# Normalised block of gated linear recurrence, sparse attention and output projection

A Trainium2 kernel in Tile, and a series of changes to it. Each change is traced through the code, then its result is given.

The kernel normalises 1024 rows of `x`, transposes them into a high and a low float32r part (`hT_h`, `hT_l`), and `mm3` forms a product from three matmuls. Four `lru` generators and `compress` are interleaved in the order of `ORD`; each `lru` makes a causal convolution, two gates and a scan, and stores its rows to `yb` in DRAM. `attention` then runs two head groups while `fill` advances the side work, and `gated`, `merge` and a last loop form the output. Matmuls run on TensorE, table functions on ScalarE, and elementwise work on VectorE and GpSimd. Tiles of one tag share slots (nine of `t`; in PSUM four `ps_s`, two `ps_t`, one `ps_o`, one `ps_f`), and waits are derived from the tile accesses.

## The inputs

The reference program's inputs, by name, type and shape:

~~~text
x: float32 [1, 1024, 1024]
norm_gain: float32 [1024]
w_in: float32 [1024, 4888]
q_norm_gain: float32 [64]
k_norm_gain: float32 [3, 64]
cmp_pe: float32 [2, 32, 64]
cmp_w1: float32 [2, 2048, 256]
cmp_b1: float32 [2, 256]
cmp_w2: float32 [2, 256, 64]
rel_bias: float32 [32, 8]
conv_w: float32 [4, 512]
conv_b: float32 [512]
lru_wa: float32 [8, 64, 64]
lru_ba: float32 [512]
lru_wx: float32 [8, 64, 64]
lru_bx: float32 [512]
lru_lambda: float32 [512]
w_proj_a: float32 [512, 1024]
w_proj_b: float32 [512, 1024]
w_out: float32 [1024, 1024]
~~~

## The kernel

This version passes the check below. Parts that the changes do not touch are left out, as marked.

~~~python
import itertools
from contextlib import ExitStack, contextmanager
import numpy as np
import concourse.bass as bass
import concourse.tile as tile
from concourse import mybir
from concourse.masks import make_identity
FT = mybir.dt.float32
FR = mybir.dt.float32r
AF = mybir.ActivationFunctionType
OP = mybir.AluOpType
AX = mybir.AxisListType
PSUM = bass.MemoryType.PSUM
DRAM = bass.MemoryType.DRAM
S = 1024
DM = 1024
NT = S // 128
NH = 8
HD = 64
EPS = 1e-6
NEG = -1e30
NF = 383
NB = 71
SMALL = (("gain", 8), ("kgain", 192), ("qgain", 64), ("w4", 128), ("lru_p", 32), ("cb1", 4), ("pe", 32))
NSMALL = sum(w for _, w in SMALL)
NROW = NF + 16 * NB
WTOK = 1048
NTILE = 9
NEV = 3
EARLY = 12
PB = (4, 2, 1, 2)
QB = ((0, 1, 0, 1, 0), (0, 1, 0, 1, 0))
FB = (0.5, 0.0, 0.5, 0.0, 0.3, 0, 0.7, 0.3, 0, 1.2, 0, 0.4, 0.0, 0.0, 0.2, 0, 0.4, 0, 0, 0.3, 0.3, 0.2, 0.8, 0, 0.4, 0, 0.2, 1.0, 1.5, 2.3, 0.3, 1.1)
BE = 1
SO = (1, 1)
FK = (0.76, 0.9, 0.55, 0.83, 0.85, 0.72, 0.76, 0.57, 0.97, 0.83, 1.48, 0.92, 1.82, 0.98, 4.13, 0.51, 1.1, 1.05, 0.77, 1.39, 1.4, 0.25, 0.33, 1.21, 1.1, 0.31, 2.28, 0.52, 1.99, 0.43, 2.43, 2.51)
F_Q = 9.66
QE = 0x77
RW = 1
LE = 1
IE = 0
ORD = "0c1c0c2c1c323"
YE = 0
JE = 15
UE = 15
C0 = 0
CE = 1
OFF = {(2, 1): 2560, (1, 1): 1536, (1, 0): 2560, (0, 1): 3584}
NPL = 3
XW = 5
PF = 1
NE = 15
FW = 256
LOWP = 0
KEEPP = 1
UPE = 0
DQ = 1
DO = 0
NSQ = 2
NEO = 1
NEP = 1
F_MIN = 1.0
LAT = 14.0
LOOK = 13
F_PREP = 1.24
F_JOB = 1.16
F_LEAD = 3.13
UH = 600
def f(ap):
    return ap.bitcast(FT)
def fr(ap):
    return ap.bitcast(FR)
def build(tc, A, out, dbg=None):
    with ExitStack() as ctx:
        _build(ctx, tc, A, out, dbg)
def _build(ctx, tc, A, out, dbg):
    nc = tc.nc
    dbg = dbg or {}
    V, C, G, T = nc.vector, nc.scalar, nc.gpsimd, nc.tensor
    EN = (G, V)
    dma = nc.sync.dma_start
    def dst(o, i):
        (dma, nc.gpsimd.dma_start, nc.scalar.dma_start)[DQ if tail else 0](o, i)
    def pool(name, bufs=1, space=None):
        st = ctx.enter_context(ExitStack())
        kw = {"space": space} if space else {}
        return st, st.enter_context(tc.tile_pool(name=name, bufs=bufs, **kw))
    _, K = pool("const")
    _, ST = pool("stream")
    _, PS = pool("psum", 1, PSUM)
    _, DR = pool("dram", 1, DRAM)
    @contextmanager
    def urgent(by):
        tc.cur_priority -= by
        yield
        tc.cur_priority += by
    def ps(name, bufs):
        return PS.tile([128, 512], FT, name=name, bufs=bufs)
    def ps_s():
        return ps("ps_s", PB[0])
    def ps_t():
        return ps("ps_t", PB[1])
    def ps_o():
        return ps("ps_o", PB[2])
    def ps_f(most):
        if tail:
            return next(tail[0])()[:, 0:most]
        return (ps("ps_f", PF) if PF else ps_s())[:, 0:min(most, FW)]
    def ps_5():
        return next(early)()
    def rotation():
        n = PB[0] + PF
        return itertools.cycle([(lambda: ps("ps_f", PF)) if k * PF // n != (k + 1) * PF // n else ps_s for k in range(n)])
    early = rotation()
    def ta(dt=FT):
        return K.tile([128, S], dt, name="t", bufs=NTILE)
    tail = []
    def te():
        if tail:
            return next(tail[1])
        return K.tile([128, 512], FT, name="ev", bufs=NEV)
    def te2(tag):
        return K.tile([128, 512], FT, name=tag, bufs={"eo": NEO, "ep": NEP}[tag])
    def t_st():
        return K.tile([128, 512], FT, name="st", bufs=4)
    def t_l(h, k):
        return K.tile([128, 4096], FR, name=("big_l0", "big_l1")[h]).rearrange("p (k n) -> p k n", k=k)
    def p_slc():
        return K.tile([128, 4 * WTOK], FT, name="p_slc", bufs=1)
    def p_win():
        return K.tile([128, 2560], FT, name="p_win", bufs=1)
    def mm3(o, lh, ll, rh, rl, first, last):
        T.matmul(o, lh, rh, start=first, stop=False)
        T.matmul(o, lh, rl, start=False, stop=False)
        T.matmul(o, ll, rh, start=False, stop=last)
    def wload(raw_ap):
        raw = ST.tile([128, WTOK], FT, name="w_raw", bufs=2)[:, :raw_ap.shape[-1]]
        dma(raw, raw_ap)
        return raw
    def wsplit(raw, k, into=None, E=None):
        if into is None:
            into = [ST.tile([128, WTOK], FR, name=n, bufs=2)[:, :raw.shape[-1]] for n in ("w_hi", "w_lo")]
        hi, lo = into
        C.activation(hi, raw, AF.Copy)
        (E or (V if tail else G)).tensor_tensor(out=lo, in0=raw, in1=f(hi), op=OP.subtract)
        return [x.rearrange("p (k n) -> p k n", k=k) for x in (hi, lo)]
    def wtile(raw_ap, k, into=None, E=None):
        return wsplit(wload(raw_ap), k, into, E)
    def rsq(o, ss, eps, p, w):
        G.tensor_scalar(out=o, in0=ss, scalar1=1.0, scalar2=eps, op0=OP.mult, op1=OP.add)
        G.tensor_tensor(out=o, in0=o, in1=nhalf[0:p, 0:w], op=OP.pow)
    ident_r = K.tile([128, 128], FR, name="ident_r")
    junk = p_win()
    ident = junk[:, 2 * S:2 * S + 128]
    make_identity(nc, ident)
    G.tensor_copy(ident_r, ident)
    ident = f(ident_r)
    small = K.tile([128, NSMALL], FT, name="small")
    part = {}
    c0 = 0
    for n_, w in SMALL:
        part[n_] = small[:, c0:c0 + w]
        c0 += w
    gain = part["gain"]
    hT_h = K.tile([128, 8, S], FR, name="big_h")
    hT_l = [t_l(h, 8) for h in range(2)]
    nhalf = K.tile([128, 8], FT, name="nhalf")
    V.memset(nhalf, -0.5)
    ssq = K.tile([128, 8], FT, name="ssq")
    rstd = K.tile([128, 8], FT, name="rstd")
    xt = [ta() for _ in range(NT)]
    for tb in range(4):
        dma(xt[tb], A["x"][tb * 128:(tb + 1) * 128, :])
    first = [wload(A["w_in"][0])]
    dma(small, A["small"])
    for tb in range(4, 8):
        dma(xt[tb], A["x"][tb * 128:(tb + 1) * 128, :])
        if tb == XW:
            first.append(wload(A["w_in"][1]))
    def chunk_half(o, wh, wl, half):
        t = slice(half * 512, (half + 1) * 512)
        for kc in range(8):
            mm3(o, wh[:, kc], wl[:, kc], hT_h[:, kc, t], hT_l[half][:, kc], kc == 0, kc == 7)
    pre = {0: [], 1: []}
    w01 = []
    for half in range(2):
        xs = xt[half * 4:half * 4 + 4]
        for b in range(4):
            tb = half * 4 + b
            C.activation(junk[:, (b % 2) * S:(b % 2 + 1) * S], xs[b], AF.Square, scale=DM ** -0.5,
                         accum_out=ssq[:, tb:tb + 1])
            rsq(rstd[:, tb:tb + 1], ssq[:, tb:tb + 1], EPS, 128, 1)
            V.tensor_scalar(out=xs[b], in0=xs[b], scalar1=rstd[:, tb:tb + 1], scalar2=None, op0=OP.mult)
        for kc in range(8):
            pt = (ps_t, ps_t, ps_o)[SO[half] and kc % 3]()
            for b in range(4):
                T.transpose(pt[:, b * 128:(b + 1) * 128], xs[b][:, kc * 128:(kc + 1) * 128], ident)
            hh = hT_h[:, kc, half * 512:(half + 1) * 512]
            last_c = C.activation(hh, pt, AF.Copy, scale=gain[:, kc:kc + 1]).ins
            last_v = V.scalar_tensor_tensor(out=hT_l[half][:, kc], in0=pt,
                                   scalar=gain[:, kc:kc + 1], in1=f(hh), op0=OP.mult, op1=OP.subtract).ins
        for c in range(2):
            if not half:
                w01.append(wsplit(first[c], 8, None, EN[(CE >> c) & 1]))
            pre[c].append(ps_5())
            chunk_half(pre[c][half], *w01[c], half)
    kcT = K.tile([128, 2, 2, 64], FR, name="kcT")
    vcc = K.tile([128, 2, 2, 64], FR, name="vcc")
    with tc.issue_after(last_v):
        V.tensor_scalar(out=part["kgain"], in0=part["kgain"], scalar1=HD ** 0.5, scalar2=None, op0=OP.mult)
    kgain = part["kgain"].rearrange("p (b d) -> p b d", b=3)
    gq = part["qgain"]
    w4 = part["w4"]
    cbias = K.tile([128, NH, 64], FT, name="cbias")
    bg = K.tile([128, 2, NT, 12], FT, name="bg")
    def chunk(c):
        E = EN[(CE >> c) & 1]
        if c in pre:
            return pre.pop(c)
        wh, wl = wtile(A["w_in"][c], 8, None, E)
        s = []
        for half in range(2):
            s.append(ps_5())
            chunk_half(s[half], wh, wl, half)
        return s
    rows_t = DR.tile([NH, NROW], FT, name="rows")
    rows = rows_t[:, :]
    rel = K.tile([32, NH], FT, name="rel")
    dma(rel, A["rel"])
    for c0 in range(0, NROW, 512):
        w = min(512, NROW - c0)
        hn = ta()
        hot, neg = hn[0:32, :w], hn[0:NH, 512:512 + w]
        dma(hot, A["hot"][:, c0:c0 + w])
        dma(neg, A["neg"][:, c0:c0 + w])
        o = ps_o()
        T.matmul(o[0:NH, :w], rel, hot, start=True, stop=True)
        V.tensor_tensor(out=neg, in0=o[0:NH, :w], in1=neg, op=OP.add)
        dma(rows_t[:, c0:c0 + w], neg)
    lp = part["lru_p"].rearrange("p (a n) -> p a n", n=4)
    conv_w, conv_b, ba, bx, lam = lp[:, 0:4, :], lp[:, 4, :], lp[:, 5, :], lp[:, 6, :], lp[:, 7, :]
    vw = lambda t: t.rearrange("p (w n e) -> p w n e", w=2, n=4)
    gw_raw = vw(ta())
    gw = K.tile([128, 2, S], FR, name="bias")
    gw_h, gw_l = vw(gw[:, 0]), vw(gw[:, 1])
    G.memset(gw_raw, 0.0)
    for b in range(2):
        r = slice(b * 64, (b + 1) * 64)
        dma(gw_raw[r, :, :, r], A["lru_w"][r])
    with tc.issue_after(last_c), tc.issue_after(last_v):
        C.activation(gw_h, gw_raw, AF.Copy)
        V.tensor_tensor(out=gw_l, in0=gw_raw, in1=f(gw_h), op=OP.subtract)
        cb1 = part["cb1"].rearrange("p (j h) -> p j h", j=2)
        cb1h = K.tile([128, 2, 2], FT, name="cb1h")
        V.tensor_scalar(out=cb1h, in0=cb1, scalar1=0.5, scalar2=None, op0=OP.mult)
        pe = part["pe"].rearrange("p (j l) -> p j l", j=2)
        y = K.tile([128, 8, 4], FT, name="spt")
        V.tensor_scalar(out=y[:, 0], in0=lam, scalar1=-1.0, scalar2=None, op0=OP.mult)
        V.tensor_tensor(out=y[:, 1], in0=lam, in1=y[:, 0], op=OP.min)
        C.activation(y[:, 2], y[:, 1], AF.Exp)
        V.tensor_scalar(out=y[:, 3], in0=y[:, 2], scalar1=2.0, scalar2=None, op0=OP.add)
        V.reciprocal(y[:, 3], y[:, 3])
        V.tensor_tensor(out=y[:, 3], in0=y[:, 3], in1=y[:, 2], op=OP.mult)
        V.tensor_tensor(out=y[:, 4], in0=y[:, 3], in1=y[:, 3], op=OP.mult)
        V.memset(y[:, 5], 1.0 / 19)
        for n in (17, 15, 13, 11, 9, 7, 5, 3, 1):
            V.tensor_tensor(out=y[:, 5], in0=y[:, 5], in1=y[:, 4], op=OP.mult)
            V.tensor_scalar(out=y[:, 5], in0=y[:, 5], scalar1=1.0 / n, scalar2=None, op0=OP.add)
        V.tensor_tensor(out=y[:, 5], in0=y[:, 5], in1=y[:, 3], op=OP.mult)
        V.tensor_scalar(out=y[:, 6], in0=y[:, 0], scalar1=0.0, scalar2=0.5, op0=OP.max, op1=OP.mult)
        V.tensor_tensor(out=y[:, 5], in0=y[:, 5], in1=y[:, 6], op=OP.add)
        m4sp = K.tile([128, 4], FT, name="m4sp")
        V.tensor_scalar(out=m4sp, in0=y[:, 5], scalar1=-8.0, scalar2=None, op0=OP.mult)
        m8sp = K.tile([128, 4], FT, name="m8sp")
        V.tensor_scalar(out=m8sp, in0=m4sp, scalar1=2.0, scalar2=None, op0=OP.mult)
    yb = DR.tile([4, 128, S], FT, name="yb")
    si = K.tile([128, 2, 64 + S], FT, name="kTs", bufs=1)
    def lru(n):
        s = chunk(2 * n)
        u = ta()
        for half in range(2):
            C.activation(u[:, half * 512:(half + 1) * 512], s[half], AF.Copy)
        uc = ta()
        if C0:
            C.activation(uc, u, AF.Identity, scale=conv_w[:, 3, n:n + 1], bias=conv_b[:, n:n + 1])
        else:
            V.tensor_scalar(out=uc, in0=u, scalar1=conv_w[:, 3, n:n + 1],
                            scalar2=conv_b[:, n:n + 1], op0=OP.mult, op1=OP.add)
        for k in range(3):
            V.scalar_tensor_tensor(out=uc[:, 3 - k:], in0=u[:, 0:S - 3 + k], scalar=conv_w[:, k, n:n + 1],
                                   in1=uc[:, 3 - k:], op0=OP.mult, op1=OP.add)
        uh, ul = ta(FR), ta(FR)
        C.activation(uh, uc, AF.Copy)
        EN[UE >> n & 1].tensor_tensor(out=ul, in0=uc, in1=f(uh), op=OP.subtract)
        s = chunk(2 * n + 1)
        sg, i = si[:, n % 2, :S], ta()
        for half in range(2):
            t = slice(half * 512, (half + 1) * 512)
            C.activation(sg[:, t], s[half], AF.Tanh, scale=0.5)
            V.scalar_tensor_tensor(out=sg[:, t], in0=sg[:, t], scalar=1.0, in1=s[half], op0=OP.add, op1=OP.mult)
        yield
        r = u
        for w, b_, g_ in ((1, bx, i), (0, ba, r)):
            for half in range(2):
                s = ps_t()
                t = slice(half * 512, (half + 1) * 512)
                mm3(s, gw_h[:, w, n], gw_l[:, w, n], uh[:, t], ul[:, t], True, True)
                C.activation(g_[:, t], s, AF.Sigmoid, bias=b_[:, n:n + 1])
        halves = [slice(0, 512), slice(512, S)]
        for t in halves:
            EN[IE].tensor_tensor(out=i[:, t], in0=i[:, t], in1=uc[:, t], op=OP.mult)
        sc = m4sp[:, n:n + 1]
        a, q = ta(), ta()
        C.activation(a, r, AF.Tanh, scale=sc)
        C.activation(r, r, AF.Exp, scale=m8sp[:, n:n + 1])
        C.activation(q, a, AF.Sqrt, scale=-0.25)
        for k, t in enumerate(halves):
            V.scalar_tensor_tensor(out=q[:, t], in0=r[:, t], scalar=1.0, in1=q[:, t], op0=OP.add, op1=OP.mult)
            V.scalar_tensor_tensor(out=a[:, t], in0=r[:, t], scalar=1.0, in1=a[:, t], op0=OP.add, op1=OP.mult)
            EN[LE].tensor_scalar(out=a[:, t], in0=a[:, t], scalar1=1.0, scalar2=None, op0=OP.add)
            EN[JE >> n & 1].tensor_tensor(out=i[:, t], in0=i[:, t], in1=q[:, t], op=OP.mult)
            V.tensor_tensor_scan(out=i[:, t], data0=a[:, t], data1=i[:, t], initial=i[:, 511:512] if k else 0.0,
                                 op0=OP.mult, op1=OP.add)
            EN[YE >> n & 1].tensor_tensor(out=q[:, t], in0=i[:, t], in1=sg[:, t], op=OP.mult)
        dma(yb[n], q)
        yield
    def compress():
        big, dup = p_slc(), p_win()
        kv = [big[:, j * S:(j + 1) * S] for j in range(2)]
        for j in range(2):
            s = chunk(8 + j)
            for half in range(2):
                C.activation(kv[j][:, half * 512:(half + 1) * 512], s[half], AF.Copy)
        yield
        for j in range(2):
# ... lines 336 to 338 left out
            for g in range(2):
# ... lines 340 to 342 left out
                for b in range(2):
                    dv = d.rearrange("p (c l s) -> p c l s", l=8, s=2)
                    V.tensor_tensor(out=flat[b][:, :, g, 0:63].rearrange("p l c -> p c l"),
                                    in0=dv[:, b:b + 63, :, 0],
                                    in1=pe[:, j, None, b * 8:(b + 1) * 8].to_broadcast([128, 63, 8]), op=OP.add)
            w1 = []
            for q in range(8):
                t = te() if q % 2 else K.tile([128, 512], FT, name=("ph", "pl")[q // 2 % 2], bufs=(2, NPL)[q // 2 % 2])
# ... lines 351 to 355 left out
            for l in range(16):
                for hf in range(2):
                    T.matmul(s[hf][:, 0:128], w1[l // 2][:, l % 2, hf * 128:(hf + 1) * 128],
                             flat[l // 8][:, l % 8], start=(l == 0), stop=(l == 15))
            hs = ta()
            cw2 = hs[:, 768:896].rearrange("p (h d) -> p h d", h=2)
            dma(cw2, A["cw2"][j])
            hid, sg = [hs[:, o:o + 256].rearrange("p (h c) -> p h c", h=2) for o in (0, 256)]
            for hf in range(2):
                z = s[hf][:, 0:128]
                with urgent(UH):
                    C.activation(sg[:, hf], z, AF.Tanh, scale=0.5, bias=cb1h[:, j, hf:hf + 1])
                    V.tensor_scalar(out=hid[:, hf], in0=z, scalar1=cb1[:, j, hf:hf + 1], scalar2=None, op0=OP.add)
                    V.scalar_tensor_tensor(out=hid[:, hf], in0=sg[:, hf], scalar=1.0, in1=hid[:, hf],
                                           op0=OP.add, op1=OP.mult)
            o = ps_t()
            for g in range(2):
                for hf in range(2):
                    T.matmul(o[0:64, g * 64:(g + 1) * 64], hid[:, hf, g * 64:(g + 1) * 64], cw2[:, hf],
                             start=(hf == 0), stop=(hf == 1))
            ov = o[0:64, 0:128].rearrange("p (g d) -> p g d", g=2)
            if j == 0:
                kq = hs[0:64, 512:640].rearrange("p (g d) -> p g d", g=2)
                ss = hs[0:64, 640:642]
                for g in range(2):
                    C.activation(kq[:, g], ov[:, g], AF.Square, accum_out=ss[:, g:g + 1])
                rsq(ss, ss, 4 * HD * EPS, 64, 2)
                V.tensor_tensor(out=kq, in0=ov, in1=ss[:, :, None].to_broadcast([64, 2, 64]), op=OP.mult)
                V.tensor_tensor(out=kq, in0=kq, in1=kgain[0:64, None, 0, :].to_broadcast([64, 2, 64]), op=OP.mult)
                st = ta(FR)[0:64, 0:512].rearrange("p (g l a d) -> p g l a d", g=2, l=2, a=2)
                C.activation(st[:, :, 0], kq[:, :, None, :].to_broadcast([64, 2, 2, 64]), AF.Copy)
                V.tensor_tensor(out=st[:, :, 1], in0=kq[:, :, None, :].to_broadcast([64, 2, 2, 64]),
                                in1=f(st[:, :, 0]), op=OP.subtract)
                pt = ps_t()
                for g in range(2):
                    for hl in range(2):
                        T.transpose(fr(pt[:, (g * 2 + hl) * 64:(g * 2 + hl + 1) * 64]),
                                    st[:, g, hl].rearrange("p a d -> p (a d)"), ident_r[0:64, 0:64])
                C.activation(kcT, pt[:, 0:256].rearrange("p (g l c) -> p g l c", g=2, l=2), AF.Copy)
            else:
                for r in (slice(0, 64), slice(64, 128)):
                    C.activation(vcc[r, :, 0], ov, AF.Copy, scale=0.5)
                    V.scalar_tensor_tensor(out=vcc[r, :, 1], in0=ov, scalar=0.5, in1=f(vcc[r, :, 0]),
                                           op0=OP.mult, op1=OP.subtract)
            yield
    parts = {"0": lru(0), "1": lru(1), "2": lru(2), "3": lru(3), "c": compress()}
    for k in ORD:
        next(parts[k])
    bias = K.tile([128, NH, 256], FT, name="bias")
    for q in range(2):
        raw = ta().rearrange("p (h j) -> p h j", h=4)
        dma(raw, bass.AP(tensor=rows.tensor, offset=rows.offset + 4 * q * NROW, ap=[[1, 128], [NROW, 4], [1, 256]]))
        V.tensor_copy(bias[:, q * 4:(q + 1) * 4], raw[:, :, ::-1])
    raw = ta()[:, 0:512].rearrange("p (h j) -> p h j", h=8)
    for h in range(NH):
        dma(raw[:, h], bass.AP(tensor=rows.tensor, offset=rows.offset + h * NROW + NF,
                               ap=[[1, 8], [NB, 16], [1, 64]]))
    V.tensor_copy(cbias, raw[:, :, ::-1])
    qT = [ta(FR) for _ in range(4)]
    kTs = K.tile([128, 2, 64 + S], FR, name="kTs", bufs=1)
    kT = [[kTs[:, hl, 64:] for hl in range(2)], [ta(FR) for _ in range(2)]]
    vv = [ta(FR).rearrange("p (t a d) -> p t a d", t=8, a=2) for _ in range(2)]
    qkv1 = DR.tile([NT, 128, 512], FT, name="qkv1")
    def qkv(g):
        big = fr(p_slc())
        raw = [wload(A["w_tok"][g, k]) for k in range(2)]
        if RW >> g & 1:
            win = p_win()
            for k in range(2):
                raw.append(win[:, k * WTOK:(k + 1) * WTOK])
                dma(raw[2 + k], A["w_tok"][g, 2 + k])
        ws = []
        for k in range(4):
            into = [big[:, c * WTOK:(c + 1) * WTOK] for c in (2 * k - 4, 2 * k - 3)] if k > 1 else None
            if k == len(raw):
                raw.append(wload(A["w_tok"][g, k]))
            ws.append(wsplit(raw[k], 2, into, EN[(QE >> (4 * g + k)) & 1]))
        for tb in range(NT - 1, -1, -1):
            o = [ps_5(), ps_5()]
            t = slice(tb * 128, (tb + 1) * 128)
            tl = slice(tb % 4 * 128, (tb % 4 + 1) * 128)
            for kc in range(8):
                wh, wl = ws[kc // 2]
                for j in range(2):
                    c = slice(j * 262, (j + 1) * 262)
                    mm3(o[j][:, 0:262], hT_h[:, kc, t], hT_l[tb // 4][:, kc, tl], wh[:, kc % 2, c], wl[:, kc % 2, c],
                        kc == 0, kc == 7)
                if kc < 7:
                    yield 0.655
            e = te()
            with urgent(UPE if g else 0):
                C.activation(e[:, 0:262], o[0][:, 0:262], AF.Copy)
                C.activation(e[:, 262:512], o[1][:, 0:250], AF.Copy)
                (V.tensor_copy if BE else C.copy)(bg[:, g, tb], o[1][:, 250:262])
            if g:
                dma(qkv1[tb], e)
            else:
                preps.append(prep(0, tb, e))
                todo.add(tb)
            yield 0.655
        C.activation(bg[:, g], bg[:, g], AF.Tanh, scale=0.5)
        V.tensor_scalar(out=bg[:, g], in0=bg[:, g], scalar1=0.5, scalar2=0.5, op0=OP.mult, op1=OP.add)
    preps = []
    todo = set()
    def prep_stage():
        if preps:
            try:
                next(preps[0])
            except StopIteration:
                preps.pop(0)
    def prep(g, tb, e=None):
        if e is None:
            e = te2("ep")
            dma(e, qkv1[tb])
            yield
        tk = slice(tb * 128, (tb + 1) * 128)
        ev = e[:, 0:384].rearrange("p (n d) -> p n d", n=6)
        sq = K.tile([128, 6, 64], FT, name="sq", bufs=NSQ)
        C.activation(sq, ev, AF.Square)
        ss = K.tile([128, 6], FT, name="ss", bufs=2)
# ... lines 476 to 482 left out
        st = K.tile([128, 4, 2, 64], FR, name="st", bufs=4)
        C.activation(st[:, :, 0], sq[:, 0:4], AF.Copy)
        V.tensor_tensor(out=st[:, :, 1], in0=sq[:, 0:4], in1=f(st[:, :, 0]), op=OP.subtract)
        s2 = K.tile([128, 2, 2, 2, 64], FR, name="st", bufs=4)
# ... lines 487 to 511 left out
    ga = DR.tile([8, 128, S], FT, name="ga")
    gb = DR.tile([8, 128, S], FT, name="gb")
    gn = DR.tile([4, 128, S], FT, name="gn")
    yo = DR.tile([NH, 64, S], FT, name="yo")
    mb = DR.tile([8, 128, S], FT, name="mb")
    room = {}
    def scores(g, i, br, st):
# ... lines 519 to 531 left out
        if not br:
            pc = K.tile([128, 4, 64], FT, name="pc", bufs=1)
            mc = K.tile([128, 4, 4], FT, name="mxc", bufs=2)
# ... lines 535 to 539 left out
        def job(h):
            hh = g * 4 + h
            mx = K.tile([128, 12], FT, name="mx", bufs=6)
# ... lines 543 to 594 left out
    def tr(p, c0):
        pt = ps_t()
        for h in range(4):
            ins = T.transpose(pt[:, h * 128:(h + 1) * 128], p[h][:, c0:c0 + 128], ident)
        marks.append(ins.ins)
        ph = K.tile([128, 512], FR, name="ph", bufs=2)
        pl = K.tile([128, 512], FR, name="pl", bufs=NPL)
        C.activation(ph, pt, AF.Copy)
        V.tensor_tensor(out=pl, in0=pt, in1=f(ph), op=OP.subtract)
        return ph, pl
    def tr_c(pc):
        pt = ps_t()
        for q in range(2):
            ins = T.transpose(pt[:, q * 128:(q + 1) * 128], pc[:, 2 * q:2 * q + 2].rearrange("p h c -> p (h c)"), ident)
        marks.append(ins.ins)
        ph = K.tile([128, 512], FR, name="ph", bufs=2)
        pv_ = ph.rearrange("p (q h t) -> p q h t", q=2, h=2)
        for h in range(2):
            src = pt[64 * h:64 * h + 64, 0:256].rearrange("p (q t) -> p q t", q=2)
            C.activation(pv_[0:64, :, h], src, AF.Copy)
            V.tensor_tensor(out=pv_[64:128, :, h], in0=src, in1=f(pv_[0:64, :, h]), op=OP.subtract)
        return ph
    def pv(o, pp, v, first):
        vf = v.rearrange("p a d -> p (a d)")
        T.matmul(o, vf, pp[0], start=first, stop=False)
        T.matmul(o, vf, pp[1], start=False, stop=False)
    def pv_c(o, ph, v):
        T.matmul(o, v.rearrange("p a d -> p (a d)"), ph, start=False, stop=True)
    def finish(g, i, o):
        e = te2("eo")[0:64]
        C.activation(e, o[0:64], AF.Copy)
        V.tensor_tensor(out=e, in0=o[64:128], in1=e, op=OP.add)
        dma(yo[4 * g:4 * g + 4, :, i * 128:(i + 1) * 128].rearrange("h d t -> d h t"),
            e.rearrange("d (h t) -> d h t", h=4))
        finished.add((g, i))
        if g == 0:
            preps.append(prep(1, i))
            todo.add(i)
    def units(g):
        for i in range(NT - 1, -1, -1):
            st = {}
            def acc(i=i, st=st):
                if "o" not in st:
                    st["o"] = ps_o()
                return st["o"]
            def step(p, kb, b0, br, acc=acc):
                pp = tr(p, (kb - b0) * 128)
                return lambda: pv(acc(), pp, vv[br][:, kb], br == 1 and kb == b0)
            def last(i=i, st=st, acc=acc):
                ph = tr_c(st["pc"])
                def go():
                    pv_c(acc(), ph, vcc[:, g])
                    finish(g, i, st["o"])
                return go
            for br in (1, 0):
                b0 = max(0, i - 4) if br else 0
                def jobs(i=i, br=br, st=st):
                    st[br], js = scores(g, i, br, st)
                    return js
# ... lines 654 to 658 left out
    mT = {}
    def gated(half, y1):
        tk = slice(half * 512, (half + 1) * 512)
        ya = []
        for kc in range(4):
            yt, gt = te(), t_st()
            dma(yt, yo[2 * kc:2 * kc + 2, :, tk].rearrange("h d t -> (h d) t"))
            dma(gt, gn[kc, :, tk])
            V.scalar_tensor_tensor(out=yt, in0=yt, scalar=0.5, in1=gt, op0=OP.mult, op1=OP.mult)
            C.activation(gt, gt, AF.Tanh, scale=0.5)
            V.scalar_tensor_tensor(out=yt, in0=gt, scalar=1.0, in1=yt, op0=OP.add, op1=OP.mult)
            y2 = y1[:, kc] if y1 is not None else ta(FR)
            C.activation(y2[:, 0:512], yt, AF.Copy)
            V.tensor_tensor(out=y2[:, 512:], in0=yt, in1=f(y2[:, 0:512]), op=OP.subtract)
            ya.append(y2)
        return ya
    def merge(half, pa, m1, ya=None):
        tk = slice(half * 512, (half + 1) * 512)
        for m in range(8):
            if half and m == 1:
                gated_y[0] = gated(0, None)
            gt, bt = te(), t_st()
            dma(gt, ga[m, :, tk])
            dma(bt, mb[m, :, tk])
            wh, wl = pa[m // 2]
            c = slice((m % 2) * 128, (m % 2 + 1) * 128)
            q = 0
            while q < 512:
                s = ps_f(512 - q)
                w = s.shape[-1]
                for kc in range(4):
                    mm3(s, wh[:, kc, c], wl[:, kc, c], ya[kc][:, q:q + w], ya[kc][:, 512 + q:512 + q + w],
                        kc == 0, kc == 3)
                    if kc < 3:
                        yield w * 0.00126
                tq = slice(q, q + w)
                with urgent(UPE):
                    V.scalar_tensor_tensor(out=gt[:, tq], in0=gt[:, tq], scalar=1.0, in1=s, op0=OP.add, op1=OP.mult)
                q += w
                if q < 512:
                    yield w * 0.00126
            (V if tail else G).tensor_tensor(out=gt, in0=gt, in1=bt, op=OP.add)
            mt = m1[:, m] if m1 is not None else ta(FR)
            C.activation(mt[:, 0:512], gt, AF.Copy, scale=0.5)
            V.scalar_tensor_tensor(out=mt[:, 512:], in0=gt, scalar=0.5, in1=f(mt[:, 0:512]),
                                   op0=OP.mult, op1=OP.subtract)
            mT[half, m] = mt
            yield w * 0.00126
    def side_work():
# ... lines 708 to 712 left out
        def more():
            c = len(ws)
            if c < len(src):
                ws[c] = wsplit(raw.pop(0), src[c][1])
            if c + 2 < len(src):
                raw.append(wload(src[c + 2][0]))
# ... lines 719 to 791 left out
        for t in range(4):
            into = None if t < 2 else [d2[1][:, 2 * t - 4], d2[1][:, 2 * t - 3]]
            pa.append(wtile(A["w_pa"][t], 4, into))
        while (1, 4) not in finished:
            yield 0.0
        yield from merge(1, pa, K.tile([128, 8, S], FR, name="big_h"), gated_y.get(1) or gated(1, d2[0]))
# ... lines 798 to 801 left out
    pa = []
    gated_y = {}
    finished = set()
    marks = []
    side = itertools.chain(qkv1_, side_work())
    owed = [0.0]
    def fill(us):
        owed[0] += us
        while owed[0] > 0:
            p0 = tc.cur_priority
            tc.cur_priority = p0 + LOWP
            if LOOK and len(marks) >= LOOK:
                with tc.issue_after(marks[-LOOK]):
                    d = next(side, None)
            else:
                d = next(side, None)
            tc.cur_priority = p0 + (tc.cur_priority - p0 - LOWP if KEEPP else 0)
            if not d:
                owed[0] = 0.0
                return
            owed[0] -= d
    def attention():
        late = []
        def drain():
            if late:
                late.pop(0)()
        def prepare(*tbs):
            while any(x in tbs for x in todo):
                prep_stage()
                fill(F_PREP)
# ... lines 832 to 838 left out
        for j in seq[0][1]():
            j()
            fill(F_Q)
        for k, (g, jobs, steps) in enumerate(seq):
            if k == n:
                drain()
# ... lines 845 to 861 left out
            if k > 1:
                fill(FB[k])
            for q, st in enumerate(steps):
                pvk = st()
                js = [more[j] for j in range(len(more)) if at[j] == q]
                for j in js:
                    j()
                    fill(per / len(js))
                if not js:
                    fill(per)
                drain()
                late.append(pvk)
                prep_stage()
        drain()
        wo0.extend(out_weights(0))
        r1 = K.tile([128, 4, 512], FT, name="bias")
        r2 = K.tile([128, 2, 64 + S], FT, name="kTs", bufs=1)
        ring = [r1[:, k] for k in range(4)] + [r2[:, a, c:c + 512] for a in range(2) for c in (0, 512)]
        ring += [K.tile([128, 512], FT, name="ev", bufs=NEV) for _ in range(NEV)]
        tail.extend([itertools.cycle([lambda: ps("ps_f", PF)] + [ps_s] * PB[0]), itertools.cycle(ring)])
        if not pa:
            gated_y[1] = gated(1, None)
        for _ in side:
            pass
        for _ in merge(0, pa, None, gated_y[0]):
            pass
    def out_weights(nh):
        if nh == 0:
            ws, ww = fr(p_slc()), fr(p_win())
            wo = [(w[:, k * 1024:k * 1024 + 512], w[:, k * 1024 + 512:(k + 1) * 1024])
                  for w, n_ in ((ws, 4), (ww, 2)) for k in range(n_)]
            wo += [[K.tile([128, 512], FR, name=n_, bufs={"ph": 2, "pl": NPL}[n_]) for n_ in ("ph", "pl")] for _ in range(2)]
# ... lines 894 to 896 left out
        for kp in range(4):
            raw = wload(A["w_out"][nh, kp])
            for k in range(2):
                r = raw[:, k * 512:(k + 1) * 512]
                wh, wl = wo[2 * kp + k]
                C.activation(wh, r, AF.Copy)
                V.tensor_tensor(out=wl, in0=r, in1=f(wh), op=OP.subtract)
        return wo
    wo0 = []
    if True:
        attention()
    if True:
        for nh in range(2):
            c = slice(nh * 512, (nh + 1) * 512)
            wo = wo0 if nh == 0 else out_weights(1)
            for tb in (4, 5, 6, 7, 0, 1, 2, 3):
                t = slice(tb * 128, (tb + 1) * 128)
                xt = te2(("eo", "ep")[tb % 2]) if tb % 4 < 2 else te()
                dma(xt, A["x"][t, c])
                s = ps_t()
                w = 512 if (nh, tb) != (1, 3) else 256
                for c0 in range(0, 512, w):
                    d = slice(c0, c0 + w)
                    if c0:
                        s = ps_s()
                    for kc in range(8):
                        mt = mT[tb // 4, kc]
                        th = slice((tb % 4) * 128, (tb % 4 + 1) * 128)
                        tl = slice(512 + (tb % 4) * 128, 512 + (tb % 4 + 1) * 128)
                        mm3(s[:, d], mt[:, th], mt[:, tl], wo[kc][0][:, d], wo[kc][1][:, d], kc == 0, kc == 7)
                    V.tensor_tensor(out=xt[:, d], in0=s[:, d], in1=xt[:, d], op=OP.add)
                    (dma, nc.gpsimd.dma_start, nc.scalar.dma_start)[DO](out[t, nh * 512 + c0:nh * 512 + c0 + w], xt[:, d])
    if "yo" in dbg:
        dma(dbg["yo"], yo)
# ... lines 931 to 944 left out
def layout(I):
# ... lines 946 to 949 left out
    def rng(a, n):
        return list(range(a, a + n))
# ... lines 952 to 955 left out
    L = {"x": c(I["x"][0])}
# ... lines 957 to 963 left out
    L["gain"] = c(I["norm_gain"].reshape(8, 128).T)
    v4 = lambda a: a.reshape(-1, 4, 128).transpose(2, 0, 1)
    L["lru_p"] = c(np.concatenate([v4(I["conv_w"]), v4(I["conv_b"]), v4(I["lru_ba"]), v4(I["lru_bx"]),
                                   v4(I["lru_lambda"])], axis=1))
    bd = lambda a: a.reshape(4, 2, 64, 64).transpose(1, 2, 0, 3).reshape(128, 4, 64)
    L["lru_w"] = c(np.stack([bd(I["lru_wa"]), bd(I["lru_wx"])], axis=1))
    L["cw1"] = c(I["cmp_w1"].reshape(2, 16, 128, 256).transpose(2, 0, 1, 3))
    L["cw2"] = c(I["cmp_w2"].reshape(2, 2, 128, 64).transpose(0, 2, 1, 3))
    L["cb1"] = c(I["cmp_b1"].reshape(2, 2, 128).transpose(2, 0, 1))
    L["pe"] = c(I["cmp_pe"].reshape(2, 16, 2, 64).transpose(2, 3, 0, 1).reshape(128, 2, 16))
    proj = lambda a: c(a.reshape(4, 128, 4, 256).transpose(2, 1, 0, 3).reshape(4, 128, 1024))
    L["w_pa"], L["w_pb"] = proj(I["w_proj_a"]), proj(I["w_proj_b"])
    L["w_out"] = c(I["w_out"].reshape(4, 2, 128, 2, 512).transpose(3, 0, 2, 1, 4).reshape(2, 4, 128, 1024))
    L["hot"], L["neg"] = _bucket_table()
    L["w4"] = np.where(np.arange(128)[None, :] <= np.arange(128)[:, None], np.float32(NEG), np.float32(0)).astype(np.float32)
    L["rel"] = c(I["rel_bias"])
    bc = lambda a: np.broadcast_to(a.reshape(1, -1), (128, a.size))
    L["kgain"], L["qgain"] = bc(I["k_norm_gain"]), bc(I["q_norm_gain"])
    L["small"] = c(np.concatenate([L.pop(n).reshape(128, w) for n, w in SMALL], axis=1))
    return L
def kernel(**inputs):
    import concourse.bacc as _bacc
    from concourse.bass_utils import run_bass_kernel_spmd as _run
    L = layout({k: np.asarray(v) for k, v in inputs.items()})
    nc = _bacc.Bacc("TRN2", target_bir_lowering=False, num_devices=1)
    arrays, args = {}, {}
    for name, a in L.items():
        arrays[f"in_{name}"] = a
        args[name] = nc.dram_tensor(f"in_{name}", a.shape, mybir.dt.from_np(a.dtype), kind="ExternalInput").ap()
    out = nc.dram_tensor("out_0", (S, DM), FT, kind="ExternalOutput").ap()
    with tile.TileContext(nc, schedule_with_timeline_sim=True) as tc:
        build(tc, args, out)
    r = _run(nc, [arrays], core_ids=[0])
    return r.results[0]["out_0"].reshape(1, S, DM)
~~~

## The check

Each version is built for the chip and then run in the instruction-level simulator with its race detector on. The run must end, and the outputs must be finite and agree with the reference within bounds. A version can fail by a data race (a PSUM bank conflict among them), a semaphore race, a deadlock, NaN or inf, wrong values, a read of memory that it has not written, or a refusal by the build. The simulator fills memory that was never written with NaN and refuses most reads of bytes that still belong to an earlier tile. Tile gives a tile its slot at its first write; tiles of one tag take their slots in the order in which the code first writes them, while other ready work may be reordered; a deadlock over slots is found when the kernel is built.

## Change 1, to the kernel above

~~~diff
--- before.py
+++ after.py
@@ -45,6 +45,8 @@
 UE = 15
 C0 = 0
 CE = 1
+W0 = 12
+W1 = 2
 OFF = {(2, 1): 2560, (1, 1): 1536, (1, 0): 2560, (0, 1): 3584}
 NPL = 3
 XW = 5
@@ -142,7 +144,12 @@
             into = [ST.tile([128, WTOK], FR, name=n, bufs=2)[:, :raw.shape[-1]] for n in ("w_hi", "w_lo")]
         hi, lo = into
         C.activation(hi, raw, AF.Copy)
-        (E or (V if tail else G)).tensor_tensor(out=lo, in0=raw, in1=f(hi), op=OP.subtract)
+        E = E or (V if tail else G)
+        n = raw.shape[-1]
+        w = 256 if k == 4 and E is G else n
+        for c0 in range(0, n, w):
+            c = slice(c0, c0 + w)
+            E.tensor_tensor(out=lo[:, c], in0=raw[:, c], in1=f(hi[:, c]), op=OP.subtract)
         return [x.rearrange("p (k n) -> p k n", k=k) for x in (hi, lo)]
     def wtile(raw_ap, k, into=None, E=None):
         return wsplit(wload(raw_ap), k, into, E)
@@ -177,6 +184,13 @@
         dma(xt[tb], A["x"][tb * 128:(tb + 1) * 128, :])
         if tb == XW:
             first.append(wload(A["w_in"][1]))
+    zero = K.tile([128, 512], FR, name="st", bufs=4)
+    V.memset(f(zero), 0.0)
+    def busy(n):
+        o = ps("ps_f", PF)
+        for _ in range(n):
+            T.matmul(o, ident_r, zero, start=True, stop=True)
+    busy(W0)
     def chunk_half(o, wh, wl, half):
         t = slice(half * 512, (half + 1) * 512)
         for kc in range(8):
@@ -194,7 +208,10 @@
         for kc in range(8):
             pt = (ps_t, ps_t, ps_o)[SO[half] and kc % 3]()
             for b in range(4):
-                T.transpose(pt[:, b * 128:(b + 1) * 128], xs[b][:, kc * 128:(kc + 1) * 128], ident)
+                ins = T.transpose(pt[:, b * 128:(b + 1) * 128], xs[b][:, kc * 128:(kc + 1) * 128], ident).ins
+                if not half and kc == 2:
+                    with tc.issue_after(ins):
+                        busy(W1)
             hh = hT_h[:, kc, half * 512:(half + 1) * 512]
             last_c = C.activation(hh, pt, AF.Copy, scale=gain[:, kc:kc + 1]).ins
             last_v = V.scalar_tensor_tensor(out=hT_l[half][:, kc], in0=pt,
@@ -306,22 +323,21 @@
                 t = slice(half * 512, (half + 1) * 512)
                 mm3(s, gw_h[:, w, n], gw_l[:, w, n], uh[:, t], ul[:, t], True, True)
                 C.activation(g_[:, t], s, AF.Sigmoid, bias=b_[:, n:n + 1])
-        halves = [slice(0, 512), slice(512, S)]
-        for t in halves:
-            EN[IE].tensor_tensor(out=i[:, t], in0=i[:, t], in1=uc[:, t], op=OP.mult)
         sc = m4sp[:, n:n + 1]
         a, q = ta(), ta()
         C.activation(a, r, AF.Tanh, scale=sc)
-        C.activation(r, r, AF.Exp, scale=m8sp[:, n:n + 1])
-        C.activation(q, a, AF.Sqrt, scale=-0.25)
-        for k, t in enumerate(halves):
-            V.scalar_tensor_tensor(out=q[:, t], in0=r[:, t], scalar=1.0, in1=q[:, t], op0=OP.add, op1=OP.mult)
-            V.scalar_tensor_tensor(out=a[:, t], in0=r[:, t], scalar=1.0, in1=a[:, t], op0=OP.add, op1=OP.mult)
-            EN[LE].tensor_scalar(out=a[:, t], in0=a[:, t], scalar1=1.0, scalar2=None, op0=OP.add)
-            EN[JE >> n & 1].tensor_tensor(out=i[:, t], in0=i[:, t], in1=q[:, t], op=OP.mult)
-            V.tensor_tensor_scan(out=i[:, t], data0=a[:, t], data1=i[:, t], initial=i[:, 511:512] if k else 0.0,
-                                 op0=OP.mult, op1=OP.add)
-            EN[YE >> n & 1].tensor_tensor(out=q[:, t], in0=i[:, t], in1=sg[:, t], op=OP.mult)
+        C.activation(q, a, AF.Sqrt, scale=-1.0)
+        if LE == 2:
+            C.activation(r, a, AF.Copy, scale=-1.0, bias=1.0)
+        else:
+            EN[LE].tensor_scalar(out=r, in0=a, scalar1=-1.0, scalar2=1.0, op0=OP.mult, op1=OP.add)
+        V.reciprocal(r, r)
+        V.scalar_tensor_tensor(out=a, in0=a, scalar=1.0, in1=r, op0=OP.add, op1=OP.mult)
+        V.scalar_tensor_tensor(out=q, in0=q, scalar=2.0, in1=r, op0=OP.mult, op1=OP.mult)
+        EN[IE].tensor_tensor(out=i, in0=i, in1=uc, op=OP.mult)
+        EN[JE >> n & 1].tensor_tensor(out=i, in0=i, in1=q, op=OP.mult)
+        V.tensor_tensor_scan(out=q, data0=a, data1=i, initial=0.0, op0=OP.mult, op1=OP.add)
+        EN[YE >> n & 1].tensor_tensor(out=q, in0=q, in1=sg, op=OP.mult)
         dma(yb[n], q)
         yield
     def compress():
~~~

The change adds warm-up matmuls through `busy`, cuts some `wsplit` subtractions into 256-column pieces, and derives `a` and `q` in `lru` from the tanh alone over whole rows. Two things are to be checked: whether each `ps_f` tile that `busy` takes gives its slot back, and whether the new `q` times the unchanged `sg` has the scale that readers of `yb` expect.

`busy` takes `o = ps("ps_f", PF)` with `PF = 1`, which is one bank. `busy(W0)` writes its tile with 12 matmuls, and each of the four calls at `kc == 2` writes a new tile with 2. A tile is released after its last accessor, here its last matmul, so no reader is needed. `rotation()` names `ps_f` only at every fifth `ps_5()`, after these calls. The slot comes back each time.

Let A be the decay, so the tanh in `a` is T = (A-1)/(A+1). `C.activation(q, a, AF.Sqrt, scale=-1.0)` gives sqrt((1-A)/(1+A)). `r` becomes 1-T = 2/(1+A), and `V.reciprocal(r, r)` makes it (1+A)/2. Then `a` is A, and `q` is 2·sqrt((1-A)/(1+A))·(1+A)/2 = sqrt(1-A²). The replaced lines began from `scale=-0.25` and gave 0.5·sqrt(1-A²).

`sg` is still (tanh(s/2)+1)·s, which is 2·s·sigmoid(s). The removed 0.5 cancelled that 2. The scan is linear, so `dma(yb[n], q)` stores twice the intended rows for all four `n`, and no reader of `yb` is changed.

Verdict: it gives wrong values.

Result: the version gave wrong values.

~~~text
output 0 (1, 1024, 1024): relative error 2.058e-01 (under 2e-2 is asked for); farthest at (0, 448, 851): 2.1828432083129883 for 0.7239818572998047
~~~

## Change 2, to the kernel above

~~~diff
--- before.py
+++ after.py
@@ -45,6 +45,8 @@
 UE = 15
 C0 = 0
 CE = 1
+W0 = 12
+W1 = 2
 OFF = {(2, 1): 2560, (1, 1): 1536, (1, 0): 2560, (0, 1): 3584}
 NPL = 3
 XW = 5
@@ -142,7 +144,12 @@
             into = [ST.tile([128, WTOK], FR, name=n, bufs=2)[:, :raw.shape[-1]] for n in ("w_hi", "w_lo")]
         hi, lo = into
         C.activation(hi, raw, AF.Copy)
-        (E or (V if tail else G)).tensor_tensor(out=lo, in0=raw, in1=f(hi), op=OP.subtract)
+        E = E or (V if tail else G)
+        n = raw.shape[-1]
+        w = 256 if k == 4 and E is G else n
+        for c0 in range(0, n, w):
+            c = slice(c0, c0 + w)
+            E.tensor_tensor(out=lo[:, c], in0=raw[:, c], in1=f(hi[:, c]), op=OP.subtract)
         return [x.rearrange("p (k n) -> p k n", k=k) for x in (hi, lo)]
     def wtile(raw_ap, k, into=None, E=None):
         return wsplit(wload(raw_ap), k, into, E)
@@ -177,6 +184,13 @@
         dma(xt[tb], A["x"][tb * 128:(tb + 1) * 128, :])
         if tb == XW:
             first.append(wload(A["w_in"][1]))
+    zero = K.tile([128, 512], FR, name="st", bufs=4)
+    V.memset(f(zero), 0.0)
+    def busy(n):
+        o = ps("ps_f", PF)
+        for _ in range(n):
+            T.matmul(o, ident_r, zero, start=True, stop=True)
+    busy(W0)
     def chunk_half(o, wh, wl, half):
         t = slice(half * 512, (half + 1) * 512)
         for kc in range(8):
@@ -194,7 +208,10 @@
         for kc in range(8):
             pt = (ps_t, ps_t, ps_o)[SO[half] and kc % 3]()
             for b in range(4):
-                T.transpose(pt[:, b * 128:(b + 1) * 128], xs[b][:, kc * 128:(kc + 1) * 128], ident)
+                ins = T.transpose(pt[:, b * 128:(b + 1) * 128], xs[b][:, kc * 128:(kc + 1) * 128], ident).ins
+                if not half and kc == 2:
+                    with tc.issue_after(ins):
+                        busy(W1)
             hh = hT_h[:, kc, half * 512:(half + 1) * 512]
             last_c = C.activation(hh, pt, AF.Copy, scale=gain[:, kc:kc + 1]).ins
             last_v = V.scalar_tensor_tensor(out=hT_l[half][:, kc], in0=pt,
@@ -293,14 +310,15 @@
         C.activation(uh, uc, AF.Copy)
         EN[UE >> n & 1].tensor_tensor(out=ul, in0=uc, in1=f(uh), op=OP.subtract)
         s = chunk(2 * n + 1)
-        sg, i = si[:, n % 2, :S], ta()
+        si = K.tile([128, 2, 64 + S], FT, name="kTs", bufs=1)
+        sg, i = si[:, 0, :S], si[:, 1, :S]
         for half in range(2):
             t = slice(half * 512, (half + 1) * 512)
-            C.activation(sg[:, t], s[half], AF.Tanh, scale=0.5)
-            V.scalar_tensor_tensor(out=sg[:, t], in0=sg[:, t], scalar=1.0, in1=s[half], op0=OP.add, op1=OP.mult)
+            C.activation(sg[:, t], s[half], AF.Sigmoid)
+            V.tensor_tensor(out=sg[:, t], in0=sg[:, t], in1=s[half], op=OP.mult)
         yield
         r = u
-        for w, b_, g_ in ((1, bx, i), (0, ba, r)):
+        for w, b_, g_ in ((0, ba, r), (1, bx, i)):
             for half in range(2):
                 s = ps_t()
                 t = slice(half * 512, (half + 1) * 512)
~~~

The change adds `busy` matmuls, splits some `wsplit` subtractions, gives each `lru` its own `kTs` tile for `sg` and `i`, forms `sg` with Sigmoid, and swaps the gate order. Two things are to be checked: whether the single `kTs` slot can pass between interleaved `lru` generators without a cycle, and whether the scale of `sg` matches the factor carried by `q`.

Each `lru` now writes its own `kTs` tile with `bufs=1`, from `sg` before its first `yield` until the product with `sg` after it. `ORD` begins "0c1c0", so the `sg` write of `lru(1)` waits for a release that stands later in the code, in the second part of `lru(0)`. That part reads nothing of `lru(1)`. Its gates pass through `ps_t` into `u` and `si[:, 1, :S]`, which already have their slots, and then free `uh` and `ul` for `a` and `q`. Ready work may pass the blocked write, so no circle closes. The two gates are independent, so their order is free.

`sg` is now sigmoid(s)·s, with factor 1. The lines it replaces gave (tanh(s/2)+1)·s, which is 2·s·sigmoid(s).

With A the decay, `C.activation(q, a, AF.Sqrt, scale=-0.25)` gives 0.5·sqrt((1-A)/(1+A)), and multiplying by A+1 leaves 0.5·sqrt(1-A²). Those lines are untouched. Their 0.5 had been cancelled by the 2 in `sg`. Now it stays, so `yb` holds half of every recurrent row, and the output takes that branch at half weight.

Verdict: it gives wrong values.

Result: the version gave wrong values.

~~~text
output 0 (1, 1024, 1024): relative error 1.029e-01 (under 2e-2 is asked for); farthest at (0, 448, 851): -0.0054482221603393555 for 0.7239818572998047
~~~

## Change 3, to the kernel above

~~~diff
--- before.py
+++ after.py
@@ -877,10 +877,10 @@
         r1 = K.tile([128, 4, 512], FT, name="bias")
         r2 = K.tile([128, 2, 64 + S], FT, name="kTs", bufs=1)
         ring = [r1[:, k] for k in range(4)] + [r2[:, a, c:c + 512] for a in range(2) for c in (0, 512)]
-        ring += [K.tile([128, 512], FT, name="ev", bufs=NEV) for _ in range(NEV)]
-        tail.extend([itertools.cycle([lambda: ps("ps_f", PF)] + [ps_s] * PB[0]), itertools.cycle(ring)])
+        tail.extend([itertools.cycle([ps_s] * PB[0]), itertools.cycle(ring)])
         if not pa:
             gated_y[1] = gated(1, None)
+        gated_y[0] = gated(0, None)
         for _ in side:
             pass
         for _ in merge(0, pa, None, gated_y[0]):
@@ -917,8 +917,6 @@
                 w = 512 if (nh, tb) != (1, 3) else 256
                 for c0 in range(0, 512, w):
                     d = slice(c0, c0 + w)
-                    if c0:
-                        s = ps_s()
                     for kc in range(8):
                         mt = mT[tb // 4, kc]
                         th = slice((tb % 4) * 128, (tb % 4 + 1) * 128)
~~~

The change drops the `ev` tiles and `ps_f` from the tail rotations, calls `gated(0, None)` before the side work drains, and keeps the last output block in one `ps_t` tile. Two things are to be checked: whether the nine `t` slots serve every `gated` and `merge` tile without a cycle, and whether the first half of `s` stays intact until it is read.

`gated(1, None)` and `gated(0, None)` write four `t` tiles each, and `merge` calls `gated(0, None)` again at `half and m == 1`. `merge(0, pa, None, gated_y[0])` reads only the copy assigned last, so the other is released after its own writes. At most eight of `NTILE = 9` slots are then held. Both calls in `attention` stand after its last `drain()`, so `yo` is complete, and the base already lets `gated(1, None)` read `gn` at this place.

`merge(1, ...)` puts `mt` in `big_h`, and its end frees the four slots of half 1. Five slots serve `m` = 0 to 4 of half 0. The `mt` of `m` = 5 to 7 wait, but their matmuls need only `ps_s` banks, and the sums rest in `gt`, one of eight ring entries per `m`. The last matmul frees four more slots, so no circle closes.

For `(nh, tb)` = (1, 3), `w` is 256, and both passes write one bank. The first group ends at `kc == 7`. The second group's start clears written-bits over the bank but not data, as the Trainium skill's page "PSUM — Partial Sum Buffer" states, and no later matmul adds to columns 0 to 255. Accesses by two engines to one bank of one tile are serialised, so the first add reads intact sums.

Verdict: it passes the check.

Result: the version passed the check.

## Change 4, to the kernel above

~~~diff
--- before.py
+++ after.py
@@ -45,6 +45,8 @@
 UE = 15
 C0 = 0
 CE = 1
+W0 = 12
+W1 = 2
 OFF = {(2, 1): 2560, (1, 1): 1536, (1, 0): 2560, (0, 1): 3584}
 NPL = 3
 XW = 5
@@ -142,7 +144,12 @@
             into = [ST.tile([128, WTOK], FR, name=n, bufs=2)[:, :raw.shape[-1]] for n in ("w_hi", "w_lo")]
         hi, lo = into
         C.activation(hi, raw, AF.Copy)
-        (E or (V if tail else G)).tensor_tensor(out=lo, in0=raw, in1=f(hi), op=OP.subtract)
+        E = E or (V if tail else G)
+        n = raw.shape[-1]
+        w = 256 if k == 4 and E is G else n
+        for c0 in range(0, n, w):
+            c = slice(c0, c0 + w)
+            E.tensor_tensor(out=lo[:, c], in0=raw[:, c], in1=f(hi[:, c]), op=OP.subtract)
         return [x.rearrange("p (k n) -> p k n", k=k) for x in (hi, lo)]
     def wtile(raw_ap, k, into=None, E=None):
         return wsplit(wload(raw_ap), k, into, E)
@@ -177,6 +184,13 @@
         dma(xt[tb], A["x"][tb * 128:(tb + 1) * 128, :])
         if tb == XW:
             first.append(wload(A["w_in"][1]))
+    zero = K.tile([128, 512], FR, name="st", bufs=4)
+    V.memset(f(zero), 0.0)
+    def busy(n):
+        o = ps("ps_f", PF)
+        for _ in range(n):
+            T.matmul(o, ident_r, zero, start=True, stop=True)
+    busy(W0)
     def chunk_half(o, wh, wl, half):
         t = slice(half * 512, (half + 1) * 512)
         for kc in range(8):
@@ -194,7 +208,10 @@
         for kc in range(8):
             pt = (ps_t, ps_t, ps_o)[SO[half] and kc % 3]()
             for b in range(4):
-                T.transpose(pt[:, b * 128:(b + 1) * 128], xs[b][:, kc * 128:(kc + 1) * 128], ident)
+                ins = T.transpose(pt[:, b * 128:(b + 1) * 128], xs[b][:, kc * 128:(kc + 1) * 128], ident).ins
+                if not half and kc == 2:
+                    with tc.issue_after(ins):
+                        busy(W1)
             hh = hT_h[:, kc, half * 512:(half + 1) * 512]
             last_c = C.activation(hh, pt, AF.Copy, scale=gain[:, kc:kc + 1]).ins
             last_v = V.scalar_tensor_tensor(out=hT_l[half][:, kc], in0=pt,
~~~

The change adds matmuls on a zeroed `st` tile through `busy`, before and among the first transposes, and cuts some GpSimd subtractions in `wsplit` into 256-column pieces. Two things are to be checked: whether each `ps_f` tile that `busy` writes frees its slot though nothing reads it, and whether the pieces cover all of `lo` for every weight with `k == 4`.

`busy` takes `o = ps("ps_f", PF)` with `PF = 1`. `busy(W0)` puts 12 matmuls in one tile, and each of the four calls at `kc == 2` puts 2 in a new one. Each has `start=True, stop=True` and 512 columns, one bank. A release depends on a tile's accessors, and these are only its matmuls, so it follows the last of them without a reader. `tc.issue_after(ins)` adds edges only from an earlier transpose to later matmuls, so it closes no circle. In `rotation()` the test is true only for k = 4, so the four `ps_5()` calls of `pre` take `ps_s`, and `ps_f` is free for the fifth. `zero` is fully written by `V.memset` and holds one of four `st` slots until its last matmul.

For `w_pa`, `proj` gives rows of 1024, so with `k == 4` on GpSimd `range(0, n, w)` starts at 0, 256, 512 and 768. The last slice ends at 1024, so [0, n) is covered once. On VectorE `w` is `n`, one piece. `hi` is written before the loop, and each piece subtracts the same columns.

Verdict: it passes the check.

Result: the version passed the check.

## Change 5, on top of change 4

~~~diff
--- before.py
+++ after.py
@@ -380,11 +380,9 @@
             hid, sg = [hs[:, o:o + 256].rearrange("p (h c) -> p h c", h=2) for o in (0, 256)]
             for hf in range(2):
                 z = s[hf][:, 0:128]
-                with urgent(UH):
-                    C.activation(sg[:, hf], z, AF.Tanh, scale=0.5, bias=cb1h[:, j, hf:hf + 1])
-                    V.tensor_scalar(out=hid[:, hf], in0=z, scalar1=cb1[:, j, hf:hf + 1], scalar2=None, op0=OP.add)
-                    V.scalar_tensor_tensor(out=hid[:, hf], in0=sg[:, hf], scalar=1.0, in1=hid[:, hf],
-                                           op0=OP.add, op1=OP.mult)
+                C.activation(sg[:, hf], z, AF.Sigmoid, bias=cb1[:, j, hf:hf + 1])
+                V.scalar_tensor_tensor(out=hid[:, hf], in0=z, scalar=cb1[:, j, hf:hf + 1], in1=sg[:, hf],
+                                       op0=OP.add, op1=OP.mult)
             o = ps_t()
             for g in range(2):
                 for hf in range(2):
@@ -396,7 +394,7 @@
                 ss = hs[0:64, 640:642]
                 for g in range(2):
                     C.activation(kq[:, g], ov[:, g], AF.Square, accum_out=ss[:, g:g + 1])
-                rsq(ss, ss, 4 * HD * EPS, 64, 2)
+                rsq(ss, ss, HD * EPS, 64, 2)
                 V.tensor_tensor(out=kq, in0=ov, in1=ss[:, :, None].to_broadcast([64, 2, 64]), op=OP.mult)
                 V.tensor_tensor(out=kq, in0=kq, in1=kgain[0:64, None, 0, :].to_broadcast([64, 2, 64]), op=OP.mult)
                 st = ta(FR)[0:64, 0:512].rearrange("p (g l a d) -> p g l a d", g=2, l=2, a=2)
~~~

The change computes the hidden activation in `compress` with Sigmoid and one vector instruction, without raised priority, and sets the epsilon passed to `rsq` to `HD * EPS`. Two things are to be checked: whether that epsilon matches the scale of `ov` when `j == 0`, and whether the factor 0.5 in both `vcc` writes matches the scale of `ov` when `j == 1`.

With v = z + `cb1`, `sg` is now sigmoid(v), and the single vector instruction makes `hid` = v·sigmoid(v). The version it starts from made (tanh(v/2)+1)·v, which is 2·v·sigmoid(v). The matmul with `cw2` is linear, so `ov` is half of what it was. For `j == 0` the sums of squares in `ss` are a quarter, and `HD * EPS` is a quarter of `4 * HD * EPS`. The power -0.5 in `rsq` is therefore doubled, and `kq` = `ov` times `ss` is unchanged. This place holds.

For `j == 1`, `C.activation(vcc[r, :, 0], ov, AF.Copy, scale=0.5)` and the following subtraction with `scalar=0.5` are untouched. That 0.5 cancelled the 2 in the former `hid`. Now the high and low parts in `vcc` add up to half of the compressed value.

`pv_c` multiplies `ph` by `vcc` into the same `o` that `pv` fills with the other branches. `finish` adds `o[0:64]` and `o[64:128]` without a factor, so it does not restore the scale. The compressed branch enters `yo` at half weight beside branches at full weight, and the output is wrong.

Verdict: it gives wrong values.

Result: the version gave wrong values.

~~~text
output 0 (1, 1024, 1024): relative error 5.791e-02 (under 2e-2 is asked for); farthest at (0, 163, 320): 1.5818541049957275 for 1.9611868858337402
~~~

## Change 6, to the kernel above

~~~diff
--- before.py
+++ after.py
@@ -312,16 +312,18 @@
         sc = m4sp[:, n:n + 1]
         a, q = ta(), ta()
         C.activation(a, r, AF.Tanh, scale=sc)
-        C.activation(r, r, AF.Exp, scale=m8sp[:, n:n + 1])
-        C.activation(q, a, AF.Sqrt, scale=-0.25)
-        for k, t in enumerate(halves):
-            V.scalar_tensor_tensor(out=q[:, t], in0=r[:, t], scalar=1.0, in1=q[:, t], op0=OP.add, op1=OP.mult)
-            V.scalar_tensor_tensor(out=a[:, t], in0=r[:, t], scalar=1.0, in1=a[:, t], op0=OP.add, op1=OP.mult)
-            EN[LE].tensor_scalar(out=a[:, t], in0=a[:, t], scalar1=1.0, scalar2=None, op0=OP.add)
-            EN[JE >> n & 1].tensor_tensor(out=i[:, t], in0=i[:, t], in1=q[:, t], op=OP.mult)
-            V.tensor_tensor_scan(out=i[:, t], data0=a[:, t], data1=i[:, t], initial=i[:, 511:512] if k else 0.0,
-                                 op0=OP.mult, op1=OP.add)
-            EN[YE >> n & 1].tensor_tensor(out=q[:, t], in0=i[:, t], in1=sg[:, t], op=OP.mult)
+        C.activation(q, a, AF.Sqrt, scale=-1.0)
+        if LE == 2:
+            C.activation(r, a, AF.Copy, scale=-1.0, bias=1.0)
+        else:
+            EN[LE].tensor_scalar(out=r, in0=a, scalar1=-1.0, scalar2=1.0, op0=OP.mult, op1=OP.add)
+        V.reciprocal(r, r)
+        V.scalar_tensor_tensor(out=a, in0=a, scalar=1.0, in1=r, op0=OP.add, op1=OP.mult)
+        V.scalar_tensor_tensor(out=q, in0=q, scalar=2.0, in1=r, op0=OP.mult, op1=OP.mult)
+        EN[IE].tensor_tensor(out=i, in0=i, in1=uc, op=OP.mult)
+        EN[JE >> n & 1].tensor_tensor(out=i, in0=i, in1=q, op=OP.mult)
+        V.tensor_tensor_scan(out=q, data0=a, data1=i, initial=0.0, op0=OP.mult, op1=OP.add)
+        EN[YE >> n & 1].tensor_tensor(out=q, in0=q, in1=sg, op=OP.mult)
         dma(yb[n], q)
         yield
     def compress():
@@ -363,11 +365,9 @@
             hid, sg = [hs[:, o:o + 256].rearrange("p (h c) -> p h c", h=2) for o in (0, 256)]
             for hf in range(2):
                 z = s[hf][:, 0:128]
-                with urgent(UH):
-                    C.activation(sg[:, hf], z, AF.Tanh, scale=0.5, bias=cb1h[:, j, hf:hf + 1])
-                    V.tensor_scalar(out=hid[:, hf], in0=z, scalar1=cb1[:, j, hf:hf + 1], scalar2=None, op0=OP.add)
-                    V.scalar_tensor_tensor(out=hid[:, hf], in0=sg[:, hf], scalar=1.0, in1=hid[:, hf],
-                                           op0=OP.add, op1=OP.mult)
+                C.activation(sg[:, hf], z, AF.Sigmoid, bias=cb1[:, j, hf:hf + 1])
+                V.scalar_tensor_tensor(out=hid[:, hf], in0=z, scalar=cb1[:, j, hf:hf + 1], in1=sg[:, hf],
+                                       op0=OP.add, op1=OP.mult)
             o = ps_t()
             for g in range(2):
                 for hf in range(2):
~~~

The change derives `a` and `q` in `lru` from the tanh alone over whole rows, and computes the hidden activation in `compress` with Sigmoid and one vector instruction. Two things are to be checked: whether `i` has been multiplied by `uc` exactly once when the scan reads it, and whether the scale of `hid` matches the constants later applied to `ov`.

The loop `for t in halves:` stays above `sc = m4sp[:, n:n + 1]`, and it already multiplies `i[:, t]` by `uc[:, t]` for both halves. The added `EN[IE].tensor_tensor(out=i, in0=i, in1=uc, op=OP.mult)` does so again over the whole row. All these accesses name the tile `i` and are ordered, so this is no race. The scan reads gate·uc²·q where gate·uc·q is meant, at every position of all four `n`.

`q` is wrong as well. With A the decay it is now sqrt(1-A²), without the former 0.5, while `sg` is still 2·s·sigmoid(s), so `yb` is doubled besides.

`hid` is now v·sigmoid(v), half of the former (tanh(v/2)+1)·v, so `ov` is halved. Against a quarter of the squares, `4 * HD * EPS` weighs four times too much for `j == 0`. For `j == 1` the 0.5 in both `vcc` writes leaves half the value. None of these stops the run, and all meet in the output comparison. The repeated `uc` changes the recurrence by a factor that varies with the data.

Verdict: it gives wrong values.

Result: the version gave wrong values.

~~~text
output 0 (1, 1024, 1024): relative error 4.272e+00 (under 2e-2 is asked for); farthest at (0, 890, 314): -38.83775329589844 for -0.7766764760017395
~~~
